# A change to a kernel

A Trainium2 kernel in Tile for eight cores. Each change is traced through the code before it is run; then its result is given, and at the end why.

## The inputs

From the reference program:

~~~python
D_MODEL = 1024
BATCH = 1
SEQ = 1024
DEPTH = 1
PLE_DIM = 256
WIDTH_A = 1024
CONV_A = 3
WIDTH_B = 1024
CONV_B = 31
N_GROUPS = 4
EXPERTS_PER_GROUP = 8
N_EXPERTS = N_GROUPS * EXPERTS_PER_GROUP
TOP_K_IN_GROUP = 2
D_EXPERT = 512
ROW_BLOCK = 128
EPS = 1e-6
IN_COLS = 3 * WIDTH_A + 2 * WIDTH_B + 2 * D_MODEL
kernel_name = "hybrid_conv_conformer_hiermoe_ple"
_drawn_inputs = setup_float32
def setup_float32(seed: int = 0) -> dict:
    key = jax.random.key(0)
    ks = jax.random.split(key, 32)
    n = lambda k, shape, s: jax.random.normal(k, shape, jnp.float32) * s
    L, D = DEPTH, D_MODEL
    return {
        "x": n(ks[0], (BATCH, SEQ, D), 1.0),
        "p": n(ks[1], (DEPTH, BATCH, SEQ, PLE_DIM), 1.0),
        "mix_norm_g": 1.0 + n(ks[2], (L, D), 0.02),
        "w_in": n(ks[3], (L, D, IN_COLS), D ** -0.5),
        "conv_a_w": n(ks[4], (L, CONV_A, WIDTH_A), CONV_A ** -0.5),
        "w_out_a": n(ks[5], (L, WIDTH_A, D), WIDTH_A ** -0.5),
        "conv_b_w": n(ks[6], (L, CONV_B, WIDTH_B), CONV_B ** -0.5),
        "conv_b_b": n(ks[7], (L, WIDTH_B), 0.02),
        "ln_b_g": 1.0 + n(ks[8], (L, WIDTH_B), 0.02),
        "ln_b_b": n(ks[9], (L, WIDTH_B), 0.02),
        "w_out_b": n(ks[10], (L, WIDTH_B, D), WIDTH_B ** -0.5),
        "b_gate": n(ks[11], (L, 2 * D), 0.02),
        "w_o": n(ks[12], (L, D, D), D ** -0.5),
        "ffn_norm_g": 1.0 + n(ks[13], (L, D), 0.02),
        "w_router_group": n(ks[14], (L, D, N_GROUPS), D ** -0.5),
        "b_router_group": n(ks[15], (L, N_GROUPS), 0.01),
        "w_router_expert": n(ks[16], (L, D, N_EXPERTS), D ** -0.5),
        "b_router_expert": n(ks[17], (L, N_EXPERTS), 0.01),
        "w_exp_gate": n(ks[18], (L, N_EXPERTS, D, D_EXPERT), D ** -0.5),
        "w_exp_up": n(ks[19], (L, N_EXPERTS, D, D_EXPERT), D ** -0.5),
        "w_exp_down": n(ks[20], (L, N_EXPERTS, D_EXPERT, D), D_EXPERT ** -0.5),
        "ple_norm_g": 1.0 + n(ks[21], (L, D), 0.02),
        "w_ple_gate": n(ks[22], (L, D, D), D ** -0.5),
        "w_ple_proj": n(ks[23], (L, PLE_DIM, D), PLE_DIM ** -0.5),
        "final_norm_g": 1.0 + n(ks[24], (D,), 0.02),
    }
def setup_float32(seed=0):
    import zlib
    import numpy as np
    out = dict(_drawn_inputs(seed))
    spreads = {}
    factors = {'conv_b_b': 3.19,
     'ln_b_g': 4.443,
     'ln_b_b': 10.896,
     'b_gate': 4.237,
     'b_router_group': 64.0,
     'b_router_expert': 20.176,
     'ple_norm_g': 64.0,
     'final_norm_g': 8.122,
     'ffn_norm_g': 3.361}
    for name, (base, spread) in spreads.items():
        noise = np.random.default_rng([zlib.crc32(name.encode()), seed]).standard_normal(out[name].shape)
        drawn = base * np.exp(spread * noise) if base else spread * noise
        out[name] = __import__('jax').numpy.asarray(drawn.astype(out[name].dtype))
    for name, factor in factors.items():
        out[name] = (out[name] * factor).astype(out[name].dtype)
    return out
def setup_inputs():
    return {k: jnp.asarray(v).astype(jnp.bfloat16) for k, v in setup_float32(0).items()}
~~~

## The kernel

This version passes the check below. Lines that stand in the diff are not repeated here, as marked.

~~~python
import concourse.bass as bass
# ... lines 2 to 7 stand in the diff
ACTF = mybir.ActivationFunctionType
AX = mybir.AxisListType
GROUPS = [list(range(8))]
MESH8 = ("core_a", "core_b", "hbm")
def input_shard_spec():
    return {
        "p": (None, None, MESH8, None),
        "conv_a_w": (None, None, MESH8),
        "conv_b_w": (None, None, MESH8),
        "conv_b_b": (None, MESH8),
    }
def kernel(tc, ins, outs):
    nc = tc.nc
    out = outs[0]
    V, S, G, PE = nc.vector, nc.scalar, nc.gpsimd, nc.tensor
    pid = nc.partition_id()
    from contextlib import ExitStack
    es = ExitStack()
    with es:
        const = es.enter_context(tc.sbuf_pool(name="const", bufs=1))
        big = es.enter_context(tc.sbuf_pool(name="big", bufs=1))
        act = es.enter_context(tc.sbuf_pool(name="act", bufs=1))
        work = es.enter_context(tc.sbuf_pool(name="work", bufs=2))
        es2 = ExitStack()
        early = es2.enter_context(tc.sbuf_pool(name="early", bufs=1))
        ps = es.enter_context(tc.psum_pool(name="ps", bufs=3))
        psa = es.enter_context(tc.psum_pool(name="psa", bufs=1))
        dram = es.enter_context(tc.tile_pool(name="dram", bufs=1, space=bass.MemoryType.DRAM))
        x_d = ins["x"]
        idf = const.tile([128, 128], F32, name="idf")
        G.memset(idf[:], 0.0)
        G.affine_select(out=idf[:], in_=idf[:], compare_op=ALU.not_equal, fill=1.0, base=0,
                        pattern=[[-1, 128]], channel_multiplier=1)
        idb = const.tile([128, 128], BF, name="idb")
        V.tensor_copy(out=idb[:], in_=idf[:])
        onesf = const.tile([128, 128], F32, name="onesf")
# ... lines 44 to 49 stand in the diff
        nc.scalar.dma_start(out=prg[:], in_=ins["mix_norm_g"][0, :].rearrange("(k p) -> k p", p=128))
        xall = big.tile([128, 8, 1024], BF, name="xall", tag="S2")
        xt = [xall[:, b, :] for b in range(8)]
        win = big.tile([128, 7, 8, 128], BF, name="win", tag="S3")
        w_in = ins["w_in"]
        def load_x(b):
            nc.sync.dma_start(out=xt[b], in_=x_d[0, b * 128:(b + 1) * 128, :])
        def load_w(part):
            nc.sync.dma_start(
                out=win[:, part, :, :],
                in_=w_in[0, :, bass.ds(pid * 128 + part * 1024, 128)].rearrange("(k p) c -> p k c", p=128))
        for b in range(4):
            load_x(b)
        load_w(4)
# ... lines 64 to 70 stand in the diff
        prm = const.tile([32, 128], BF, name="prm")
        nc.vector.memset(prm[:], 0.0)
        nc.gpsimd.dma_start(out=prm[0:3, :], in_=ins["conv_a_w"][0, :, :])
        nc.gpsimd.dma_start(out=prm[3:4, :], in_=ins["conv_b_b"][:, :])
        nc.gpsimd.dma_start(out=prm[6:14, :], in_=ins["ln_b_g"][0, :].rearrange("(k p) -> k p", p=128))
        nc.gpsimd.dma_start(out=prm[14:22, :], in_=ins["ln_b_b"][0, :].rearrange("(k p) -> k p", p=128))
        nc.sync.dma_start(out=prm[4:5, :], in_=ins["b_gate"][:, bass.ds(pid * 128, 128)])
        nc.sync.dma_start(out=prm[5:6, :], in_=ins["b_gate"][:, bass.ds(pid * 128 + 1024, 128)])
        for part in (1, 2, 0, 5, 6):
            load_w(part)
        wbig = {}
        for n, tg_ in (("w_out_b", "S4"), ("w_out_a", "S5"), ("w_o", "S6")):
            wbig[n] = big.tile([128, 8, 1024], BF, name=n, tag=tg_)
            for q in range(2):
                nc.sync.dma_start(out=wbig[n][:, 4 * q:4 * q + 4, :], in_=ins[n][0, q * 512:(q + 1) * 512, :].rearrange("(k p) c -> p k c", p=128))
        wpp = act.tile([128, 2, 1024], BF, name="wpp")
        nc.sync.dma_start(out=wpp[:], in_=ins["w_ple_proj"][0, :, :].rearrange("(k p) c -> p k c", p=128))
        xown = act.tile([128, 1024], BF, name="xown")
        nc.sync.dma_start(out=xown[:], in_=x_d[0, bass.ds(pid * 128, 128), :])
        pown = act.tile([128, 256], BF, name="pown")
        nc.sync.dma_start(out=pown[:], in_=ins["p"][0, 0, :, :])
        wr = const.tile([128, 8, 36], BF, name="wr")
        nc.gpsimd.dma_start(out=wr[:, :, 0:4], in_=ins["w_router_group"][0, :, :].rearrange("(k p) c -> p k c", p=128))
        nc.gpsimd.dma_start(out=wr[:, :, 4:36], in_=ins["w_router_expert"][0, :, :].rearrange("(k p) c -> p k c", p=128))
# ... lines 95 to 100 stand in the diff
        nc.gpsimd.dma_start(out=gple[:], in_=ins["ple_norm_g"][0:1, :].broadcast_to((128, 1024)))
        gfin = const.tile([128, 1024], BF, name="gfin")
        nc.gpsimd.dma_start(out=gfin[:], in_=ins["final_norm_g"][:].unsqueeze(0).broadcast_to((128, 1024)))
        pq_ = ps.tile([128, 8], BF, name="pq_", tag="tp")
        PE.transpose(pq_[:], prg[:], idb[0:8, 0:8])
        gmix = const.tile([128, 8], F32, name="gmix")
        V.tensor_copy(out=gmix[:], in_=pq_[:])
        def rstd_of(ss, name, n=1):
            ms = work.tile([128, n], F32, name=name + "m", tag=f"ms{n}")
            V.tensor_scalar(out=ms[:], in0=ss, scalar1=1.0 / 1024, scalar2=1e-6, op0=ALU.mult, op1=ALU.add)
            r = work.tile([128, n], F32, name=name + "r", tag=f"rs{n}")
            G.tensor_tensor(out=r[:], in0=ms[:], in1=neghalf[:].broadcast_to((128, n)), op=ALU.pow)
            return r
        hhi = big.tile([128, 8, 1024], F16, name="hhi", tag="S0")
        hlo = big.tile([128, 8, 1024], F16, name="hlo", tag="S1")
        Rb = early.tile([128, 1024], F32, name="Rb")
        for hf in range(2):
            hs = slice(hf * 512, (hf + 1) * 512)
            for k in range(8):
                tp = ps.tile([128, 512], BF, name="tp", tag="tp")
                for b in range(4):
                    PE.transpose(tp[:, b * 128:(b + 1) * 128], xall[:, hf * 4 + b, k * 128:(k + 1) * 128], idb[:])
                S.activation(out=hhi[:, k, hs], in_=tp[:], func=ACTF.Copy, scale=gmix[:, k:k + 1])
                V.scalar_tensor_tensor(out=hlo[:, k, hs], in0=tp[:], scalar=gmix[:, k:k + 1],
                                       in1=hhi[:, k, hs], op0=ALU.mult, op1=ALU.subtract)
            ss = work.tile([128, 4], F32, name="ssx")
            for b in range(4):
                sq = work.tile([128, 1024], BF, name="sq", tag="w2k", bufs=5)
                if b % 2 == 0:
                    S.activation(out=sq[:], in_=xt[hf * 4 + b], func=ACTF.Square, accum_out=ss[:, b:b + 1])
                else:
                    V.scalar_tensor_tensor(out=sq[:], in0=xt[hf * 4 + b], scalar=1.0, in1=xt[hf * 4 + b],
                                           op0=ALU.mult, op1=ALU.mult, accum_out=ss[:, b:b + 1])
# ... lines 134 to 140 stand in the diff
        pp = ps.tile([128, 32], BF, name="pp", tag="tp")
        PE.transpose(pp[:], prm[:], idb[0:32, 0:32])
        par = const.tile([128, 32], F32, name="par")
        V.tensor_copy(out=par[:], in_=pp[:])
# ... lines 145 to 151 stand in the diff
            PE.transpose(pw[:, c, :], cro[:, c, :, :].rearrange("m j i -> m (j i)"), idb[0:8, 0:8])
        wst = const.tile([128, 4, 8], BF, name="wst")
        V.tensor_copy(out=wst[:], in_=pw[:])
        dmask = const.tile([128, 32], F32, name="dmask")
        V.tensor_reduce(out=dmask[:], in_=idf[:].rearrange("p (j i) -> p i j", i=32), axis=AX.X, op=ALU.add)
        ws = early.tile([128, 4, 8, 32], F16, name="ws")
        V.scalar_tensor_tensor(out=ws[:].rearrange("p c m i -> p (c m) i"),
                               in0=wst[:].rearrange("p c m -> p (c m)").unsqueeze(2).broadcast_to((128, 32, 32)), scalar=0.5,
                               in1=dmask[:].unsqueeze(1).broadcast_to((128, 32, 32)), op0=ALU.mult, op1=ALU.mult)
        UW = 1056
        u2 = early.tile([128, 2, UW + 4], F16, name="u2", tag="u2")
        V.memset(u2[:, :, 0:30], 0.0)
        V.memset(u2[:, :, 1054:UW + 4], 0.0)
        us_ = big.tile([128, 4, 2, UW], F16, name="us_", tag="S2")
        sendA = early.tile([128, 8, 128], F32, name="sendA", tag="sA")
        sendG = early.tile([128, 8, 2, 128], F32, name="sendG")
        sendB = early.tile([128, 8, 128], F32, name="sendB", tag="sB")
        s = early.tile([128, 1026], F32, name="s", tag="s")
        V.memset(s[:, 0:2], 0.0)
        def proj(part, h, tag="mm"):
            p_ = ps.tile([128, 512], F32, name=f"pj{part}", tag=tag, bufs=3)
            for k in range(8):
                PE.matmul(p_[:], win[:, part, k, :], hhi[:, k, h * 512:(h + 1) * 512], start=(k == 0), stop=False)
                PE.matmul(p_[:], win[:, part, k, :], hlo[:, k, h * 512:(h + 1) * 512], start=False, stop=(k == 7))
            return p_
        def scaled(p_, h, name):
            t = work.tile([128, 512], F32, name=name, tag="w2k", bufs=5)
            V.tensor_tensor(out=t[:], in0=p_[:], in1=Rb[:, h * 512:(h + 1) * 512], op=ALU.mult)
            return t
        for h in range(2):
            us = slice(30 + h * 512, 30 + (h + 1) * 512)
            th = scaled(proj(4, h), h, "th")
            S.activation(out=th[:], in_=th[:], func=ACTF.Tanh, scale=0.5)
            tv = scaled(proj(3, h), h, "tv")
            V.scalar_tensor_tensor(out=tv[:], in0=th[:], scalar=1.0, in1=tv[:], op0=ALU.add, op1=ALU.mult)
            S.activation(out=u2[:, 0, us], in_=tv[:], func=ACTF.Copy)
            V.tensor_tensor(out=u2[:, 1, us], in0=tv[:], in1=u2[:, 0, us], op=ALU.subtract)
        for c in range(4):
            for j in range(4):
                nc.sync.dma_start(out=us_[32 * j:32 * j + 32, c, :, :], in_=u2[32 * c:32 * c + 32, :, j:j + UW])
        for h in range(2):
            acs = scaled(proj(1, h), h, "acs")
            V.tensor_tensor(out=acs[:], in0=acs[:], in1=Rb[:, h * 512:(h + 1) * 512], op=ALU.mult)
            pax = proj(2, h)
            V.tensor_tensor(out=s[:, 2 + h * 512:2 + (h + 1) * 512], in0=acs[:], in1=pax[:], op=ALU.mult)
        for h in range(2):
            pc = ps.tile([128, 512], F32, name="pc", tag="mm", bufs=3)
            for m in range(8):
                for q in range(2):
                    for c in range(4):
                        o = h * 512 + 4 * m
                        PE.matmul(pc[32 * c:32 * c + 32, :], ws[:, c, m, :], us_[:, c, q, o:o + 512],
                                  start=(m == 0 and q == 0), stop=(m == 7 and q == 1))
            S.activation(out=sendB[:, 4 * h:4 * h + 4, :], in_=pc[:].rearrange("p (b t) -> p b t", t=128),
                         func=ACTF.Identity, bias=par[:, 3:4])
        def a2a(dst, src, pat):
            with tc.collective(replica_groups=GROUPS, shared_outs=[dst], sems=1) as cc:
                (rs,) = cc.sems
                inc = cc.remote_dma_broadcast_einops(dst, src, remote_sem=rs, rearrange=pat)
                cc.wait_inc(rs, 16, acquire=[dst])
        def allgather(dst, src, pat):
            with tc.collective(replica_groups=GROUPS, shared_outs=[dst], sems=1) as cc:
                (rs,) = cc.sems
                cc.remote_dma_broadcast_einops(dst, src, remote_sem=rs, repeat=pat)
                cc.wait_inc(rs, 16, acquire=[dst])
        recvA = early.tile([128, 8, 128], F32, name="recvA")
        recvG = early.tile([128, 8, 2, 128], F32, name="recvG")
        recvB = early.tile([128, 8, 128], F32, name="recvB")
        a2a(recvB[:], sendB[:], "R P S F -> S P R F")
        for h in range(2):
            c1 = work.tile([128, 512], F32, name="c1", tag="w2k", bufs=5)
            V.tensor_scalar(out=c1[:], in0=s[:, 2 + h * 512:2 + h * 512 + 512], scalar1=par[:, 2:3], scalar2=None, op0=ALU.mult)
            V.scalar_tensor_tensor(out=c1[:], in0=s[:, 1 + h * 512:1 + h * 512 + 512], scalar=par[:, 1:2], in1=c1[:],
                                   op0=ALU.mult, op1=ALU.add)
            V.scalar_tensor_tensor(out=c1[:], in0=s[:, h * 512:h * 512 + 512], scalar=par[:, 0:1], in1=c1[:],
                                   op0=ALU.mult, op1=ALU.add)
            tb = scaled(proj(0, h), h, "tb")
            V.tensor_tensor(out=sendA[:, 4 * h:4 * h + 4, :], in0=c1[:].rearrange("p (b t) -> p b t", t=128),
                            in1=tb[:].rearrange("p (b t) -> p b t", t=128), op=ALU.mult)
        a2a(recvA[:], sendA[:], "R P S F -> S P R F")
        for h in range(2):
            for j in range(2):
                tg = scaled(proj(5 + j, h), h, "tg")
# ... lines 235 to 240 stand in the diff
            S.activation(out=hi[:], in_=src, func=ACTF.Copy)
            V.tensor_tensor(out=lo[:], in0=src, in1=hi[:], op=ALU.subtract)
            return hi, lo
        def ymat(w, hi, lo, hb):
            py = ps.tile([128, 4, 128], F32, name="py", tag="mm", bufs=3)
            for db in range(4):
                for r in range(8):
                    wsl = wbig[w][:, r, (hb * 4 + db) * 128:(hb * 4 + db + 1) * 128]
                    PE.matmul(py[:, db, :], wsl, hi[:, r, :], start=(r == 0), stop=False)
                    PE.matmul(py[:, db, :], wsl, lo[:, r, :], start=False, stop=(r == 7))
            return py
        uh = early.tile([128, 8, 128], F16, name="ucth", tag="sph", bufs=2)
        S.activation(out=uh[:], in_=recvB[:], func=ACTF.Copy)
# ... lines 254 to 260 stand in the diff
        sqb = early.tile([128, 8, 128], F32, name="sqb", tag="sB")
        S.activation(out=sqb[:], in_=dd[:], func=ACTF.Square)
# ... lines 263 to 271 stand in the diff
        for r in range(8):
            S.activation(out=ubf[:, r, :], in_=dd[:, r, :], func=ACTF.Silu, scale=par[:, LNG + r:LNG + r + 1], bias=par[:, LNB + r:LNB + r + 1])
        uh, ul = split(ubf[:], "ub")
        yb = early.tile([128, 8, 128], F32, name="yb", tag="s")
        for hb in range(2):
            py = ymat("w_out_b", uh, ul, hb)
            S.activation(out=yb[:, hb * 4:hb * 4 + 4, :], in_=py[:], func=ACTF.Copy)
        sah, sal = split(recvA[:], "sa")
        mg = early.tile([128, 8, 128], F32, name="mg", tag="sA")
        for hb in range(2):
            hb4 = slice(hb * 4, hb * 4 + 4)
            V.scalar_tensor_tensor(out=yb[:, hb4, :], in0=recvG[:, hb4, 1, :], scalar=1.0, in1=yb[:, hb4, :], op0=ALU.add, op1=ALU.mult)
            py = ymat("w_out_a", sah, sal, hb)
            V.scalar_tensor_tensor(out=mg[:, hb4, :], in0=recvG[:, hb4, 0, :], scalar=1.0, in1=py[:], op0=ALU.add, op1=ALU.mult)
            V.tensor_tensor(out=mg[:, hb4, :], in0=mg[:, hb4, :], in1=yb[:, hb4, :], op=ALU.add)
        mh, ml = split(mg[:], "mg")
        x2 = act.tile([128, 1024], F32, name="x2")
        for h in range(2):
            po = ps.tile([128, 512], F32, name="po", tag="mm", bufs=3)
            for r in range(8):
                PE.matmul(po[:], mh[:, r, :], wbig["w_o"][:, r, h * 512:(h + 1) * 512], start=(r == 0), stop=False)
# ... lines 293 to 315 stand in the diff
            PE.matmul(pr[:], h2T[:, k, :], wrf[:, k, :], start=(k == 0), stop=(k == 7))
        lg = work.tile([128, 36], F32, name="lg")
        V.tensor_tensor(out=lg[:], in0=pr[:], in1=brb[:], op=ALU.add)
        gm = work.tile([128, 1], F32, name="gm")
        V.reduce_max(out=gm[:], in_=lg[:, 0:4], axis=AX.X)
        ngm = work.tile([128, 1], F32, name="ngm")
        V.tensor_scalar(out=ngm[:], in0=gm[:], scalar1=-1.0, scalar2=None, op0=ALU.mult)
        eg = work.tile([128, 4], F32, name="eg")
        gs = work.tile([128, 1], F32, name="gs")
        S.activation(out=eg[:], in_=lg[:, 0:4], func=ACTF.Exp, bias=ngm[:], accum_out=gs[:])
        pen = work.tile([128, 4], F32, name="pen")
        V.tensor_scalar(out=pen[:], in0=lg[:, 0:4], scalar1=gm[:], scalar2=-1e30, op0=ALU.is_lt, op1=ALU.mult)
        el = work.tile([128, 4, 8], F32, name="el")
        V.tensor_tensor(out=el[:], in0=lg[:, 4:36].rearrange("p (g e) -> p g e", e=8),
                        in1=pen[:].unsqueeze(2).broadcast_to((128, 4, 8)), op=ALU.add)
        elf = el[:].rearrange("p g e -> p (g e)")
        t8 = work.tile([128, 8], F32, name="t8")
        V.max(out=t8[:], in_=elf)
        nv1 = work.tile([128, 1], F32, name="nv1")
        V.tensor_scalar(out=nv1[:], in0=t8[:, 0:1], scalar1=-1.0, scalar2=None, op0=ALU.mult)
        ex = work.tile([128, 32], F32, name="ex")
        S.activation(out=ex[:], in_=elf, func=ACTF.Exp, bias=nv1[:])
        wm = work.tile([128, 32], F32, name="wm")
        den = work.tile([128, 1], F32, name="den")
        V.scalar_tensor_tensor(out=wm[:], in0=elf, scalar=t8[:, 1:2], in1=ex[:], op0=ALU.is_ge, op1=ALU.mult, accum_out=den[:])
        V.tensor_tensor(out=den[:], in0=den[:], in1=gs[:], op=ALU.mult)
        V.reciprocal(out=den[:], in_=den[:])
# ... lines 343 to 405 stand in the diff
            PE.transpose(tpp[:, k, :], pown[:, k * 128:(k + 1) * 128], idb[:])
        pT = act.tile([128, 2, 128], BF, name="pT")
        V.tensor_copy(out=pT[:], in_=tpp[:])
        for h in range(2):
            pq = ps.tile([128, 512], F32, name="pq", tag="mm")
            for k in range(2):
                PE.matmul(pq[:], pT[:, k, :], wpp[:, k, h * 512:(h + 1) * 512], start=(k == 0), stop=(k == 1))
            pg = ps.tile([128, 512], F32, name="pgg", tag="tp")
            for k in range(8):
                PE.matmul(pg[:], hpT[:, k, :], wbig["w_ple_gate"][:, k, h * 512:(h + 1) * 512], start=(k == 0), stop=(k == 7))
            tg = work.tile([128, 512], F32, name="tg", tag="w2k", bufs=5)
            S.activation(out=tg[:], in_=pg[:], func=ACTF.Tanh, scale=0.5)
            V.scalar_tensor_tensor(out=tg[:], in0=tg[:], scalar=1.0, in1=pq[:], op0=ALU.add, op1=ALU.mult)
# ... lines 419 to 427 stand in the diff
        nc.sync.dma_start(out=out[0, :, :].rearrange("(r p) f -> p r f", p=128), in_=oall[:])
~~~

## The check

Each version is built for the chip and then run in the instruction-level simulator with its race detector on. The run must end, and the outputs must be finite and agree with the reference within bounds. A version can fail by a data race, a semaphore race, a deadlock, NaN or inf, wrong values, a read of memory that it has not written, or a refusal by the build. The simulator fills memory that was never written with NaN and refuses most reads of bytes that still belong to an earlier tile. Tile gives a tile its slot at its first write; tiles of one tag take their slots in the order in which the code first writes them, while other ready work may be reordered; a deadlock over slots is found when the kernel is built. The race detector takes semaphore waits and drains, with what follows from them, as order. Queue order serves between TensorE's matmuls and transposes, except in the row-tile case below; on another engine it does not order a compute instruction's write after an earlier compute instruction's read, whatever the distance. It also counts as data races, when nothing orders them, two engines on one PSUM bank and 32-partition quadrant, reads included; two matmuls from different row tiles of one tiling mode into one bank and quadrant; and two Pool instructions in which different Q7 cores both read or both write the same 16 partitions, the cores being counted from each operand's start partition. A wait on an engine's compute instruction covers its earlier compute instructions. Most reads of SBUF or PSUM bytes last written under another tensor's name are refused, padding included.

## Change 1, to the kernel above

~~~diff
--- before.py
+++ after.py
@@ -2,6 +2,7 @@
 import concourse.tile as tile
 from concourse import mybir
 F32 = mybir.dt.float32
+I32 = mybir.dt.int32
 F16 = mybir.dt.float16
 BF = mybir.dt.bfloat16
 ALU = mybir.AluOpType
@@ -44,6 +45,20 @@
         V.memset(onesf[:], 1.0)
         onesh = const.tile([128, 128], F16, name="onesh")
         V.memset(onesh[:], 1.0)
+        onesb = const.tile([128, 128], BF, name="onesb")
+        V.memset(onesb[:], 1.0)
+        upb = const.tile([128, 128], BF, name="upb")
+        G.affine_select(out=upb[:], in_=onesb[:], compare_op=ALU.is_ge, fill=0.0, base=0,
+                        pattern=[[1, 128]], channel_multiplier=-1)
+        iot = const.tile([128, 512], F16, name="iot")
+        G.iota(iot[:], pattern=[[1, 512]], base=0, channel_multiplier=0, allow_small_or_imprecise_dtypes=True)
+        V.memset(iot[:, 511:512], -5000.0)
+        tok1 = const.tile([128, 8], F32, name="tok1")
+        G.iota(tok1[:], pattern=[[128, 8]], base=1, channel_multiplier=1, allow_small_or_imprecise_dtypes=True)
+        Hd = dram.tile([1024, 1024], BF, name="Hd")
+        Yd = dram.tile([1024, 1024], BF, name="Yd")
+        zt = work.tile([128, 1024], BF, name="zt", tag="w2k", bufs=5)
+        V.memset(zt[:], 0.0)
         neghalf = const.tile([128, 1], F32, name="neghalf")
         V.memset(neghalf[:], -0.5)
         prg = const.tile([8, 128], BF, name="prg")
@@ -64,7 +79,7 @@
         load_w(3)
         for b in range(4, 8):
             load_x(b)
-        crow = const.tile([8, 4, 128], BF, name="crow")
+        crow = early.tile([8, 4, 128], BF, name="crow")
         nc.vector.memset(crow[:], 0.0)
         nc.gpsimd.dma_start(out=crow[0:7, :, :], in_=ins["conv_b_w"][0, 0:28, :].rearrange("(m j) c -> m j c", j=4))
         nc.gpsimd.dma_start(out=crow[7:8, 0:3, :], in_=ins["conv_b_w"][0:1, 28:31, :])
@@ -95,6 +110,7 @@
         brb = const.tile([128, 36], BF, name="brb")
         nc.gpsimd.dma_start(out=brb[:, 0:4], in_=ins["b_router_group"][0:1, :].broadcast_to((128, 4)))
         nc.gpsimd.dma_start(out=brb[:, 4:36], in_=ins["b_router_expert"][0:1, :].broadcast_to((128, 32)))
+        nc.gpsimd.dma_start(out=Yd[:].rearrange("(b p) n -> p b n", p=128), in_=zt[:].unsqueeze(1).broadcast_to((128, 8, 1024)))
         gff = const.tile([128, 1024], BF, name="gff")
         nc.gpsimd.dma_start(out=gff[:], in_=ins["ffn_norm_g"][0:1, :].broadcast_to((128, 1024)))
         gple = const.tile([128, 1024], BF, name="gple")
@@ -134,7 +150,7 @@
             r = rstd_of(ss[:], "x", 4)
             pb = ps.tile([128, 512], F32, name="pb", tag="tp")
             for b in range(4):
-                dg = work.tile([128, 128], F32, name="dg")
+                dg = work.tile([128, 128], F32, name="dg", bufs=2)
                 V.tensor_scalar(out=dg[:], in0=idf[:], scalar1=r[:, b:b + 1], scalar2=None, op0=ALU.mult)
                 PE.matmul(pb[:, b * 128:(b + 1) * 128], onesf[:], dg[:], start=True, stop=True)
             S.activation(out=Rb[:, hs], in_=pb[:], func=ACTF.Copy)
@@ -145,7 +161,7 @@
         hbias = const.tile([128, 2], F32, name="hbias")
         V.tensor_scalar(out=hbias[:], in0=par[:, 4:6], scalar1=0.5, scalar2=None, op0=ALU.mult)
         LNG, LNB = 6, 14
-        cro = const.tile([8, 4, 4, 32], BF, name="cro")
+        cro = early.tile([8, 4, 4, 32], BF, name="cro")
         V.tensor_copy(out=cro[:], in_=crow[:].rearrange("m j (c i) -> m c j i", c=4))
         pw = ps.tile([128, 4, 8], BF, name="pw", tag="tp")
         for c in range(4):
@@ -235,6 +251,12 @@
                 S.activation(out=sendG[:, 4 * h:4 * h + 4, j, :], in_=tg[:].rearrange("p (b t) -> p b t", t=128),
                              func=ACTF.Tanh, scale=0.5, bias=hbias[:, j:j + 1])
         a2a(recvG[:].rearrange("p r i t -> p r (i t)"), sendG[:].rearrange("p r i t -> p r (i t)"), "R P S F -> S P R F")
+        wgu, wdn = [], []
+        for e in range(4):
+            wt = big.tile([128, 2, 8, 512], BF, name=f"wgu{e}", tag=f"S{(2, 3, 0, 1)[e]}")
+            for j, n in enumerate(("w_exp_gate", "w_exp_up")):
+                nc.sync.dma_start(out=wt[:, j], in_=ins[n][0, bass.ds(pid + 8 * e, 1), :, :].rearrange("o (k p) c -> p (o k) c", p=128))
+            wgu.append(wt)
         def split(src, nm):
             hi = early.tile([128, 8, 128], F16, name=nm + "h", tag="sph", bufs=2)
             lo = early.tile([128, 8, 128], F16, name=nm + "l", tag="spl", bufs=2)
@@ -254,7 +276,7 @@
         pm = psa.tile([128, 128], F32, name="pm", tag="ln")
         for r in range(8):
             PE.matmul(pm[:], onesh[:], uh[:, r, :], start=(r == 0), stop=(r == 7))
-        mu = work.tile([128, 128], F32, name="mu")
+        mu = work.tile([128, 128], F32, name="mu", bufs=1)
         V.tensor_scalar(out=mu[:], in0=pm[:], scalar1=1.0 / 1024, scalar2=None, op0=ALU.mult)
         dd = early.tile([128, 8, 128], F32, name="dd", tag="u2")
         V.tensor_tensor(out=dd[:], in0=recvB[:], in1=mu[:].unsqueeze(1).broadcast_to((128, 8, 128)), op=ALU.subtract)
@@ -263,9 +285,9 @@
         pv = psa.tile([128, 128], F32, name="pv", tag="ln")
         for r in range(8):
             PE.matmul(pv[:], onesf[:], sqb[:, r, :], start=(r == 0), stop=(r == 7))
-        var = work.tile([128, 128], F32, name="var")
+        var = work.tile([128, 128], F32, name="var", bufs=1)
         V.tensor_scalar(out=var[:], in0=pv[:], scalar1=1.0 / 1024, scalar2=1e-6, op0=ALU.mult, op1=ALU.add)
-        rsb = work.tile([128, 128], F32, name="rsb")
+        rsb = work.tile([128, 128], F32, name="rsb", bufs=1)
         G.tensor_tensor(out=rsb[:], in0=var[:], in1=neghalf[:].broadcast_to((128, 128)), op=ALU.pow)
         V.tensor_tensor(out=dd[:], in0=dd[:], in1=rsb[:].unsqueeze(1).broadcast_to((128, 8, 128)), op=ALU.mult)
         ubf = early.tile([128, 8, 128], F32, name="ubf", tag="sB")
@@ -293,23 +315,28 @@
                 PE.matmul(po[:], ml[:, r, :], wbig["w_o"][:, r, h * 512:(h + 1) * 512], start=False, stop=(r == 7))
             V.scalar_tensor_tensor(out=x2[:, h * 512:(h + 1) * 512], in0=po[:], scalar=0.5, in1=xown[:, h * 512:(h + 1) * 512],
                                    op0=ALU.mult, op1=ALU.add)
+        for q in range(2):
+            wt = big.tile([128, 2, 4, 1024], BF, name=f"wdn{q}", tag=f"S{4 + q}")
+            for j in range(2):
+                nc.sync.dma_start(out=wt[:, j], in_=ins["w_exp_down"][0, bass.ds(pid + 8 * (2 * q + j), 1), :, :].rearrange("o (k p) c -> p (o k) c", p=128))
+            wdn.append(wt)
         es2.close()
         late = es.enter_context(tc.sbuf_pool(name="late", bufs=1))
-        junk = late.tile([128, 1024], BF, name="junk", tag="E2")
+        junk = late.tile([128, 1024], BF, name="junk", tag="hE", bufs=2)
         ss2 = work.tile([128, 1], F32, name="ss2")
         S.activation(out=junk[:], in_=x2[:], func=ACTF.Square, accum_out=ss2[:])
         r2 = rstd_of(ss2[:], "f")
-        h2 = late.tile([128, 1024], F32, name="h2", tag="A4")
+        h2 = late.tile([128, 1024], F32, name="h2", tag="ah", bufs=2)
         V.scalar_tensor_tensor(out=h2[:], in0=x2[:], scalar=r2[:], in1=gff[:], op0=ALU.mult, op1=ALU.mult)
-        h2T = late.tile([128, 8, 128], F32, name="h2T", tag="B4")
-        h2Tb = late.tile([128, 8, 128], BF, name="h2Tb")
+        h2b = late.tile([128, 1024], BF, name="h2b", tag="oh")
+        S.activation(out=h2b[:], in_=h2[:], func=ACTF.Copy)
+        h2T = late.tile([128, 8, 128], F32, name="h2T", tag="ah", bufs=2)
         for hb in range(2):
             tq = ps.tile([128, 4, 128], F32, name="tq", tag="mm")
             for k in range(4):
                 PE.transpose(tq[:, k, :], h2[:, (hb * 4 + k) * 128:(hb * 4 + k + 1) * 128], idf[:])
             V.tensor_copy(out=h2T[:, hb * 4:hb * 4 + 4, :], in_=tq[:])
-            S.activation(out=h2Tb[:, hb * 4:hb * 4 + 4, :], in_=tq[:], func=ACTF.Copy)
-        wrf = const.tile([128, 8, 36], F32, name="wrf")
+        wrf = late.tile([128, 8, 36], F32, name="wrf")
         V.tensor_copy(out=wrf[:], in_=wr[:])
         pr = ps.tile([128, 36], F32, name="pr", tag="mm")
         for k in range(8):
@@ -343,63 +370,151 @@
         Gw = act.tile([128, 8, 4], F32, name="Gw")
         V.tensor_scalar(out=Gw[:].rearrange("p e g -> p g e"), in0=wm[:].rearrange("p (g e) -> p g e", e=8),
                         scalar1=den[:], scalar2=None, op0=ALU.mult)
-        h2all = big.tile([128, 8, 1024], BF, name="h2all", tag="S6")
         Gall = act.tile([128, 8, 4], F32, name="Gall")
-        allgather(h2all[:], h2Tb[:].rearrange("p k t -> p (k t)"), "R p f -> S p R f")
         a2a(Gall[:], Gw[:], "R P S F -> S P R F")
-        h2v = h2all[:].rearrange("p r (k t) -> p r k t", t=128)
-        part_d = dram.tile([1024, 1024], BF, name="part_d")
-        acc = [late.tile([128, 1024], F32, name=f"acc{b}") for b in range(4)]
-        for h in range(2):
-          for e in range(4):
-            wgu = big.tile([128, 2, 8, 512], BF, name="wgu", tag=f"S{e}")
-            wg, wu = wgu[:, 0], wgu[:, 1]
-            wd = big.tile([128, 4, 1024], BF, name="wd", tag=f"S{4+e%2}")
-            nc.sync.dma_start(out=wg, in_=ins["w_exp_gate"][0, bass.ds(pid + 8 * e, 1), :, :].rearrange("o (k p) c -> p (o k) c", p=128))
-            nc.sync.dma_start(out=wu, in_=ins["w_exp_up"][0, bass.ds(pid + 8 * e, 1), :, :].rearrange("o (k p) c -> p (o k) c", p=128))
-            nc.sync.dma_start(out=wd[:], in_=ins["w_exp_down"][0, bass.ds(pid + 8 * e, 1), :, :].rearrange("o (k p) c -> p (o k) c", p=128))
-            if True:
-                ahT = late.tile([128, 4, 512], BF, name="ahT", bufs=2)
+        allgather(Hd[:], h2b[:], "R p f -> S (R p) f")
+        Mgb = work.tile([128, 4, 8], BF, name="Mgb")
+        V.tensor_scalar(out=Mgb[:], in0=Gall[:].rearrange("p b g -> p g b"), scalar1=0.0, scalar2=None, op0=ALU.is_gt)
+        Mf = Mgb[:].rearrange("p g b -> p (g b)")
+        ptot = ps.tile([128, 32], F32, name="ptot", tag="tp")
+        PE.matmul(ptot[:], onesb[:], Mf, start=True, stop=True)
+        ppre = ps.tile([128, 32], F32, name="ppre", tag="tp")
+        PE.matmul(ppre[:], upb[:], Mf, start=True, stop=True)
+        tot = work.tile([128, 32], F32, name="tot")
+        V.tensor_copy(out=tot[:], in_=ptot[:])
+        incl = work.tile([128, 32], F32, name="incl")
+        V.tensor_tensor_scan(out=incl[:], data0=onesf[:, 0:32], data1=tot[:], initial=0.0, op0=ALU.mult, op1=ALU.add)
+        excl = work.tile([128, 32], F32, name="excl")
+        V.tensor_tensor(out=excl[:], in0=incl[:], in1=tot[:], op=ALU.subtract)
+        NCH = 3
+        ivf = work.tile([1, 2, NCH, 4], F32, name="ivf")
+        iv = act.tile([1, 2 * NCH * 4 + 1], I32, name="iv")
+        for c in range(NCH):
+            for w_, src in ((0, excl[0:1, 0:32:8]), (1, incl[0:1, 7:32:8])):
+                V.tensor_scalar(out=ivf[:, w_, c, :], in0=src, scalar1=-511.0 * c, scalar2=0.0, op0=ALU.add, op1=ALU.max)
+        V.tensor_scalar(out=ivf[:], in0=ivf[:], scalar1=511.0, scalar2=None, op0=ALU.min)
+        V.tensor_tensor(out=ivf[:, 1], in0=ivf[:, 1], in1=ivf[:, 0], op=ALU.subtract)
+        V.tensor_scalar(out=ivf[:, 1], in0=ivf[:, 1], scalar1=1.0, scalar2=None, op0=ALU.max)
+        V.tensor_copy(out=iv[:, 0:24], in_=ivf[:].rearrange("p w c g -> p (w c g)"))
+        V.tensor_copy(out=iv[:, 24:25], in_=incl[0:1, 31:32])
+        slot = work.tile([128, 8], F32, name="slot")
+        V.tensor_tensor(out=excl[:], in0=excl[:], in1=ppre[:], op=ALU.add)
+        V.tensor_tensor(out=excl[:], in0=excl[:], in1=Mf, op=ALU.mult)
+        V.tensor_reduce(out=slot[:], in_=excl[:].rearrange("p (g b) -> p b g", g=4), axis=AX.X, op=ALU.add)
+        V.tensor_scalar(out=slot[:], in0=slot[:], scalar1=-1.0, scalar2=None, op0=ALU.add)
+        gsum = work.tile([128, 8], F32, name="gsum")
+        V.tensor_reduce(out=gsum[:], in_=Gall[:], axis=AX.X, op=ALU.add)
+        vals = work.tile([128, 8, 4], F16, name="vals")
+        V.tensor_copy(out=vals[:, :, 0], in_=tok1[:])
+        V.tensor_copy(out=vals[:, :, 1], in_=gsum[:])
+        V.tensor_tensor(out=vals[:, :, 2], in0=gsum[:], in1=vals[:, :, 1], op=ALU.subtract)
+        ET = mybir.EngineType
+        hTs = late.tile([128, 8, 1024], BF, name="hTs")
+        V.memset(hTs[:, :, 512:1024], 0.0)
+        Pm = [ps.tile([128, 512], F32, name=f"Pm{q}", tag="mm") for q in range(3)]
+        Pm += [psa.tile([128, 512], F32, name=f"Pl{q}", tag="ln" if q == 0 else "ln2") for q in range(2)]
+        SG = [work.tile([128, 512], F32, name=f"SG{q}", tag="w2k", bufs=5) for q in range(3)]
+        for t_ in Pm + SG:
+            V.memset(t_[:], 0.0)
+        cnt = [0, 0]
+        def pbank():
+            cnt[0] += 1
+            return Pm[cnt[0] % 5]
+        yTs = big.tile([128, 8, 1024], BF, name="yTs", tag="S6")
+        def chunk(c):
+            slc = slot
+            if c:
+                slc = work.tile([128, 8], F32, name="slc")
+                V.tensor_scalar(out=slc[:], in0=slot[:], scalar1=-511.0 * c, scalar2=None, op0=ALU.add)
+            oh = late.tile([128, 8, 512], F16, name="oh", tag="oh")
+            for b in range(8):
+                V.tensor_scalar(out=oh[:, b, :], in0=iot[:], scalar1=slc[:, b:b + 1], scalar2=None, op0=ALU.is_equal)
+            pi = ps.tile([128, 4, 4], F32, name="pi", tag="tp")
+            for i in range(4):
+                for b in range(8):
+                    PE.matmul(pi[:, i, 0:3], oh[:, b, i * 128:(i + 1) * 128], vals[:, b, 0:3], start=(b == 0), stop=(b == 7))
+            idxs = work.tile([128, 4], I32, name="idxs")
+            V.tensor_scalar(out=idxs[:], in0=pi[:, :, 0], scalar1=-1.0, scalar2=None, op0=ALU.add)
+            idxg = work.tile([128, 4], I32, name="idxg")
+            V.tensor_scalar(out=idxg[:], in0=pi[:, :, 0], scalar1=-1.0, scalar2=0.0, op0=ALU.add, op1=ALU.max)
+            wsl = work.tile([128, 4], F32, name="wsl")
+            V.tensor_copy(out=wsl[:], in_=pi[:, :, 1])
+            V.tensor_tensor(out=wsl[:], in0=wsl[:], in1=pi[:, :, 2], op=ALU.add)
+            _, vn = nc.values_load_multi_w_load_instructions(iv[0:1, 12 + 4 * c:16 + 4 * c], engines=[ET.PE, ET.Activation], min_val=1, max_val=511)
+            _, vb = nc.values_load_multi_w_load_instructions(iv[0:1, 4 * c:4 * c + 4], engines=[ET.DVE, ET.Activation], min_val=0, max_val=511)
+            for i in range(4):
+                rw = late.tile([128, 1024], BF, name="rw", tag="rw", bufs=4)
+                G.indirect_dma_start(out=rw[:], out_offset=None, in_=Hd[:, :],
+                                     in_offset=bass.IndirectOffsetOnAxis(ap=idxg[:, i:i + 1], axis=0))
+                tpx = ps.tile([128, 8, 128], BF, name="tpx", tag="tp")
+                for k in range(8):
+                    PE.transpose(tpx[:, k, :], rw[:, k * 128:(k + 1) * 128], idb[:])
+                if i % 2 == 0:
+                    V.tensor_copy(out=hTs[:, :, i * 128:(i + 1) * 128], in_=tpx[:])
+                else:
+                    S.activation(out=hTs[:, :, i * 128:(i + 1) * 128], in_=tpx[:], func=ACTF.Copy)
+            pes = [PE.shape_register(g) for g in range(4)]
+            acs_ = [S.shape_register(g) for g in range(4)]
+            for g in range(4):
+                PE.move_shape([pes[g]], [[(1, vn[g])]])
+                S.move_shape([acs_[g]], [[(1, vn[g])]])
+            for g in range(4):
+                hE = late.tile([128, 8, 512], BF, name="hE", tag="hE", bufs=2)
+                V.tensor_copy(out=hE[:], in_=hTs[:, :, bass.ds(vb[g], 512)])
+                ah = late.tile([128, 4, 512], BF, name="ah", tag="ah", bufs=2)
                 for ft in range(4):
-                    pg = ps.tile([128, 512], F32, name="pg", tag="mm")
+                    pg = pbank()
                     for k in range(8):
-                        PE.matmul(pg[:], wg[:, k, ft * 128:(ft + 1) * 128], h2v[:, 4 * h:4 * h + 4, k, :], start=(k == 0), stop=(k == 7))
-                    sg = work.tile([128, 512], F32, name="sg", tag="w2k", bufs=5)
-                    S.activation(out=sg[:], in_=pg[:], func=ACTF.Silu)
-                    pu = ps.tile([128, 512], F32, name="pu", tag="tp")
+                        PE.matmul(pg[:].shape_from_register(pes[g]), wgu[g][:, 0, k, ft * 128:(ft + 1) * 128],
+                                  hE[:, k, :].shape_from_register(pes[g]), start=(k == 0), stop=(k == 7))
+                    sg = SG[ft % 3]
+                    S.activation(out=sg[:].shape_from_register(acs_[g]), in_=pg[:].shape_from_register(acs_[g]), func=ACTF.Silu)
+                    pu = pbank()
                     for k in range(8):
-                        PE.matmul(pu[:], wu[:, k, ft * 128:(ft + 1) * 128], h2v[:, 4 * h:4 * h + 4, k, :], start=(k == 0), stop=(k == 7))
-                    V.tensor_tensor(out=ahT[:, ft, :], in0=sg[:], in1=pu[:], op=ALU.mult)
-                for tb in range(4):
-                    b = h * 4 + tb
-                    for dh in range(2):
-                        pd = ps.tile([128, 512], F32, name="pd", tag="mm")
-                        for ft in range(4):
-                            PE.matmul(pd[:], ahT[:, ft, tb * 128:(tb + 1) * 128], wd[:, ft, dh * 512:(dh + 1) * 512], start=(ft == 0), stop=(ft == 3))
-                        if e == 0:
-                            V.tensor_scalar(out=acc[b % 4][:, dh * 512:(dh + 1) * 512], in0=pd[:], scalar1=Gall[:, b, e:e + 1], scalar2=None, op0=ALU.mult)
-                        else:
-                            V.scalar_tensor_tensor(out=acc[b % 4][:, dh * 512:(dh + 1) * 512], in0=pd[:], scalar=Gall[:, b, e:e + 1],
-                                                   in1=acc[b % 4][:, dh * 512:(dh + 1) * 512], op0=ALU.mult, op1=ALU.add)
-          for b in range(4 * h, 4 * h + 4):
-            ob = work.tile([128, 1024], BF, name="ob", tag="w2k", bufs=5)
-            S.activation(out=ob[:], in_=acc[b % 4][:], func=ACTF.Copy)
-            nc.sync.dma_start(out=part_d[b * 128:(b + 1) * 128, :], in_=ob[:])
-        ymoe = late.tile([128, 1024], BF, name="ymoe")
+                        PE.matmul(pu[:].shape_from_register(pes[g]), wgu[g][:, 1, k, ft * 128:(ft + 1) * 128],
+                                  hE[:, k, :].shape_from_register(pes[g]), start=(k == 0), stop=(k == 7))
+                    V.tensor_tensor(out=ah[:, ft, :], in0=sg[:], in1=pu[:], op=ALU.mult)
+                for db in range(8):
+                    py = pbank()
+                    for ft in range(4):
+                        PE.matmul(py[:].shape_from_register(pes[g]), wdn[g // 2][:, g % 2, ft, db * 128:(db + 1) * 128],
+                                  ah[:, ft, :].shape_from_register(pes[g]), start=(ft == 0), stop=(ft == 3))
+                    if db % 2 == 0:
+                        V.tensor_copy(out=yTs[:, db, bass.ds(vb[g], 512)], in_=py[:])
+                    else:
+                        S.activation(out=yTs[:, db, bass.ds(vb[g], 512)], in_=py[:], func=ACTF.Copy)
+            for i in range(4):
+                tpo = ps.tile([128, 8, 128], BF, name="tpo", tag="tp")
+                for k in range(8):
+                    PE.transpose(tpo[:, k, :], yTs[:, k, i * 128:(i + 1) * 128], idb[:])
+                yr = late.tile([128, 1024], BF, name="yr", tag="rw", bufs=4)
+                if i % 2 == 0:
+                    V.tensor_scalar(out=yr[:], in0=tpo[:].rearrange("p k t -> p (k t)"), scalar1=wsl[:, i:i + 1], scalar2=None, op0=ALU.mult)
+                else:
+                    S.activation(out=yr[:], in_=tpo[:].rearrange("p k t -> p (k t)"), func=ACTF.Copy, scale=wsl[:, i:i + 1])
+                G.indirect_dma_start(out=Yd[:, :], out_offset=bass.IndirectOffsetOnAxis(ap=idxs[:, i:i + 1], axis=0),
+                                     in_=yr[:], in_offset=None, bounds_check=1023, oob_is_err=False)
+        chunk(0)
+        total = nc.values_load(iv[0:1, 24:25], min_val=0, max_val=1024)
+        with tc.If(total > 511):
+            chunk(1)
+            chunk(2)
+        ymoe = late.tile([128, 1024], BF, name="ymoe", tag="oh")
         from concourse.kernels.custom_comms.mesh import tile_mesh_reducescatter_device
-        tile_mesh_reducescatter_device(tc, ymoe[:], part_d[:], "R (S p) n -> S p n", replica_groups=GROUPS)
-        wbig["w_ple_gate"] = big.tile([128, 8, 1024], BF, name="wpleg", tag="S6")
+        tile_mesh_reducescatter_device(tc, ymoe[:], Yd[:], "R (S p) n -> S p n", replica_groups=GROUPS)
+        wbig["w_ple_gate"] = big.tile([128, 8, 1024], BF, name="wpleg", tag="S2")
         nc.sync.dma_start(out=wbig["w_ple_gate"][:], in_=ins["w_ple_gate"][0, :, :].rearrange("(k p) c -> p k c", p=128))
         V.tensor_tensor(out=x2[:], in0=x2[:], in1=ymoe[:], op=ALU.add)
         ss3 = work.tile([128, 1], F32, name="ss3")
+        junk = late.tile([128, 1024], BF, name="junk", tag="hE", bufs=2)
         S.activation(out=junk[:], in_=x2[:], func=ACTF.Square, accum_out=ss3[:])
         r3 = rstd_of(ss3[:], "p")
-        hp = late.tile([128, 1024], BF, name="hp", tag="C2")
+        hp = late.tile([128, 1024], BF, name="hp", tag="rw", bufs=4)
         V.scalar_tensor_tensor(out=hp[:], in0=x2[:], scalar=r3[:], in1=gple[:], op0=ALU.mult, op1=ALU.mult)
         tp3 = ps.tile([128, 8, 128], BF, name="tp3", tag="tp")
         for k in range(8):
             PE.transpose(tp3[:, k, :], hp[:, k * 128:(k + 1) * 128], idb[:])
-        hpT = late.tile([128, 8, 128], BF, name="hpT", tag="D2")
+        hpT = late.tile([128, 8, 128], BF, name="hpT", tag="rw", bufs=4)
         V.tensor_copy(out=hpT[:], in_=tp3[:])
         tpp = ps.tile([128, 2, 128], BF, name="tpp", tag="tp")
         for k in range(2):
@@ -419,9 +534,10 @@
             V.scalar_tensor_tensor(out=x2[:, h * 512:(h + 1) * 512], in0=tg[:], scalar=0.5, in1=x2[:, h * 512:(h + 1) * 512],
                                    op0=ALU.mult, op1=ALU.add)
         ss4 = work.tile([128, 1], F32, name="ss4")
+        junk = late.tile([128, 1024], BF, name="junk", tag="hE", bufs=2)
         S.activation(out=junk[:], in_=x2[:], func=ACTF.Square, accum_out=ss4[:])
         r4 = rstd_of(ss4[:], "o")
-        ofin = late.tile([128, 1024], BF, name="ofin", tag="C2")
+        ofin = late.tile([128, 1024], BF, name="ofin", tag="rw", bufs=4)
         V.scalar_tensor_tensor(out=ofin[:], in0=x2[:], scalar=r4[:], in1=gfin[:], op0=ALU.mult, op1=ALU.mult)
         oall = big.tile([128, 8, 1024], BF, name="oall", tag="S0")
         allgather(oall[:], ofin[:], "R p f -> S p R f")
~~~

### Trace

1. Hunks in order.
   - Constants: `onesb`, `upb`, `iot`, `tok1`, `zt` (tag `w2k`), DRAM tiles `Hd` and `Yd`.
   - `crow` and `cro` move from `const` to `early`.
   - `Yd` is filled from `zt` by a Pool-queue DMA.
   - `dg` has `bufs=2`; `mu`, `var`, `rsb` have `bufs=1`.
   - `wgu0..3` load into S2, S3, S0, S1; `wdn0..1` into S4, S5.
   - The late pool is retagged (`hE`, `ah`, `oh`, `rw`); `h2b` is new.
   - The dense expert loop becomes prefix sums, `chunk(c)` with gather, register-shaped matmuls and scatter, and an `If`.
   - The tail uses `Yd`; `wpleg` goes to S2.

2. Constants. `upb` keeps 1 where i − p >= 0, so as lhsT it sums rows p <= i, an inclusive prefix. `iot` is 0..510 with −5000 at 511, exact in fp16. `tok1[p,b]` = 128b + p + 1, at most 1024, also exact. The `V.memset` on `iot` follows the Pool iota on the same tile, and Tile generates that semaphore.

3. Zero fill. `zt` is written by `V.memset(zt[:], 0.0)` before the DMA reads it. The destination names each Yd row once, and the repeated source is legal. Later scatters write the same tile `Yd`, so Tile orders them after the fill.

4. Weight prefetch. Are the slots free? S2 holds `us_`, last read by the `pc` matmuls; S3 `win` and S0/S1 `hhi`/`hlo` are last read by `proj(5 + j, h)`. The new writes stand after all of them in code. `wdn` takes S4/S5 after `ymat` used `w_out_b` and `w_out_a`. `wgu` is 2·8·512·2 = 16384 bytes and `wdn` 2·4·1024·2 = 16384. The tag orders show no cycle.

5. SBUF, in bytes.
   - big: S2 is 4·2·1056·2 = 16896, six others at 16384, 115200 in all.
   - late: hE 16384, ah 8192, oh 8192, wrf 1152, hTs 16384, rw 8192: 58496. early is about 57496, with crow and cro added, and is closed before late opens.
   - const: about 10848. act: wpp 4096, xown 2048, pown 512, x2 4096, Gw, Gall and iv 128 each, pT 512: 11648.
   - work: w2k 10240, dg 1024, mu/var/rsb 1536, small tiles in two buffers about 3712: 16512.
   
   The sum is 212704 against about 212,800 (about 208 KiB). It fits by only about 100 bytes if small tiles pad to 32 bytes and the unseen lines add nothing. The margin is narrow and depends on exact padding, so this place stays a risk.

6. PSUM. `ps` has tags tp and mm at 3 banks each, `psa` has ln and the new ln2: 8 banks. `Pm` takes all three mm slots after `pr`, `tq` and earlier tiles are done. Inside `chunk` only tp tiles are allocated. The next mm tile is `pq`, after the last `Pm` use. No mm tile is needed while Pm lives, so there is no slot deadlock.

7. Routing. A token has nonzero gates in one group only, through `pen`; hence a core sees it for at most one of its four experts `pid + 8g`. `Gall[p,b,g]` has b as source rank. `Mf` column is 8g + b. The scan computes 1·state + tot, giving inclusive totals. For a token of column j, slot = excl[j] + prefix − 1; the reduction over g adds zeros elsewhere. A token not served gets −1, which matches no `iot` entry. The `excl` overwrite comes after the `ivf` reads in code, and Tile keeps that WAR.

8. Register values. `ivf[:,0]` is start − 511c clipped to 0..511; `ivf[:,1]` becomes end − start, at least 1. Layout w, c, g puts counts at 12 + 4c, as loaded. Example: starts 0, 64, 130, 190, total 256 gives vb 0, 64, 130, 190 and vn 64, 66, 60, 66. For c = 1 with total 256 the starts clip to 0 and vn to 1. With total 511, slots 0..510 all fit chunk 0 and `total > 511` is false. Total 1024 needs three chunks: 511, 511, 2. Bounds `min_val`/`max_val` hold.

9. Index recovery. `oh` is fp16 and so is `vals`. Each slot column has at most one match, so `pi[:,i,0]` is token + 1 or 0. Four groups share a bank, each `start` issued only after the previous group finished; the Trainium skill's PSUM page says first_mm clears bits and leaves data, so earlier columns survive. `pi[:, :, 3]` is never read. Empty slots give idxg 0 and idxs −1, with `wsl` 0.

10. Does −1 in the scatter hit row 1023? `bounds_check=1023, oob_is_err=False` is the guard; it drops −1 if the check treats it as out of range. The Trainium skill does not say. Valid indices are unique within a scatter because slots are unique. Successive scatters write the same tile `Yd` and are ordered by Tile.

11. Dynamic shapes. Are unwritten columns read? `ah` takes full `sg` and `pu`: SG and all five Pm were memset to 0 over 512 columns. hTs 512..1023 is zeroed, 0..511 filled by four transposes, and vb + 512 <= 1023. A full `py` copy carries stale finite columns past vn. First trip: g = 0 has vb 0, so yTs 0..511 is all written. g = 1 overwrites from 64, g = 2 from 130, last g = 3 from 190, so each valid slot keeps its own expert's value. The stale tail falls on slots with `wsl` 0, finite times zero. Column 511 never matches a token.

12. Engines of the registers: `pes` on PE with vn on PE, `acs_` on Activation with vn there, vb on DVE and Activation, which are the two engines indexing with it. Bank rotation: pg and pu alternate through five banks, so the Silu read of a bank precedes its rewrite five allocations later; that is the same tile, so Tile serialises it and the bank accesses.

13. Operands. `V.tensor_tensor(out=ah..., in0=sg, in1=pu)` has one PSUM input; so have `wsl` with `pi` and `excl` with `ppre`. `tpx` is 8·128·2 = 2048 bytes, one bank, and is bf16 like its source. Pool touches no PSUM; its DMAs are on SBUF and DRAM.

14. Gather. `Hd` rows are R·128 + p, filled by the acquired allgather, matching token ids. The rounding of y to bf16 in yTs is one extra step against the fp32 accumulator; each core serves a token once, so the change is small. In the tail, `wpleg` waits for wgu0's last reader after the `If`, and each `junk` is allocated anew.

15. No certain fault was found. The riskiest new access is the register-sized write of `sg`/`pu` followed by a full-width read, closed by `for t_ in Pm + SG: V.memset(t_[:], 0.0)`. Behind it stand the close SBUF total, which would be refused at build, and the negative scatter index. The forecast is a pass.

Verdict before the run: it passes the check (chance of passing: 70 in 100).

### Result

The version passed the check.

## Why change 1 passed

A near version read memory that it had not written, or went out of bounds:

~~~text
concourse.bass_interp.WorkerFailure: Worker process crashed during simulation: 1 (exit code 1), 2 (exit code 1), 3 (exit code 1), 4 (exit code 1), 5 (exit code 1), 6 (exit code 1), 7 (exit code 1), 8 (exit code 1)
Worker 1 raised RuntimeError: Attempt to read data for sbuf tensor sg_1569 (id: 152) accessed memory that's potentially conflicting with
- c1_750 (line 238, id: 81)
(The other workers' errors are in this exception's `raised`, and on stderr.)
~~~

From that version to this one:

~~~diff
--- before.py
+++ after.py
@@ -412,4 +412,13 @@
         hTs = late.tile([128, 8, 1024], BF, name="hTs")
         V.memset(hTs[:, :, 512:1024], 0.0)
+        Pm = [ps.tile([128, 512], F32, name=f"Pm{q}", tag="mm") for q in range(3)]
+        Pm += [psa.tile([128, 512], F32, name=f"Pl{q}", tag="ln" if q == 0 else "ln2") for q in range(2)]
+        SG = [work.tile([128, 512], F32, name=f"SG{q}", tag="w2k", bufs=5) for q in range(3)]
+        for t_ in Pm + SG:
+            V.memset(t_[:], 0.0)
+        cnt = [0, 0]
+        def pbank():
+            cnt[0] += 1
+            return Pm[cnt[0] % 5]
         yTs = big.tile([128, 8, 1024], BF, name="yTs", tag="S6")
         def chunk(c):
@@ -455,11 +464,11 @@
                 ah = late.tile([128, 4, 512], BF, name="ah", tag="ah", bufs=2)
                 for ft in range(4):
-                    pg = ps.tile([128, 512], F32, name="pg", tag="mm")
+                    pg = pbank()
                     for k in range(8):
                         PE.matmul(pg[:].shape_from_register(pes[g]), wgu[g][:, 0, k, ft * 128:(ft + 1) * 128],
                                   hE[:, k, :].shape_from_register(pes[g]), start=(k == 0), stop=(k == 7))
-                    sg = work.tile([128, 512], F32, name="sg", tag="w2k", bufs=5)
+                    sg = SG[ft % 3]
                     S.activation(out=sg[:].shape_from_register(acs_[g]), in_=pg[:].shape_from_register(acs_[g]), func=ACTF.Silu)
-                    pu = ps.tile([128, 512], F32, name="pu", tag="mm")
+                    pu = pbank()
                     for k in range(8):
                         PE.matmul(pu[:].shape_from_register(pes[g]), wgu[g][:, 1, k, ft * 128:(ft + 1) * 128],
@@ -467,5 +476,5 @@
                     V.tensor_tensor(out=ah[:, ft, :], in0=sg[:], in1=pu[:], op=ALU.mult)
                 for db in range(8):
-                    py = ps.tile([128, 512], F32, name="pd", tag="mm")
+                    py = pbank()
                     for ft in range(4):
                         PE.matmul(py[:].shape_from_register(pes[g]), wdn[g // 2][:, g % 2, ft, db * 128:(db + 1) * 128],
~~~

The place that could most easily break is `V.tensor_tensor(out=ah[:, ft, :], in0=sg[:], in1=pu[:], op=ALU.mult)`. It reads 512 columns, while the Silu and the matmuls before it write only `vn[g]` columns through `shape_from_register`. The load sets `max_val=511`, so at least column 511 stays unwritten on every trip. The `py` copies read full width in the same way.

In this version `for t_ in Pm + SG: V.memset(t_[:], 0.0)` writes all 512 columns of five PSUM tiles and three `SG` tiles once, under the names that are read later. `pbank()` and `SG[ft % 3]` reuse those same tiles, so a short write leaves only zeros or finite older values past `vn[g]`. In `ah` those columns are not read, because the matmuls on `ah` are register-shaped too. In `yTs` they are overwritten by the next expert's `bass.ds(vb[g], 512)` write, meet `wsl` 0, or lie past column 511, where no transpose reads.

The near version took a new `sg` from `w2k` on each trip. Its message names `sg_1569` against `c1_750`: `c1` has that tag, and its bytes past the short write were never rewritten as `sg`. The reading instruction is not named, but the full-width multiply is the only one in the code that reads `sg`. The fresh `pg`, `pu` and `pd` tiles were short-written too, but no message names them.

The rule is the check's: most reads of SBUF or PSUM bytes last written under another tensor's name are refused.

The trace in hindsight. Step 11 decided it: it set the full reads of `sg`, `pu` and `py` against the register-sized writes and closed them with the memsets. 

Step 5's total recounts to 212704 bytes, but rests on a padding assumption and leaves out whatever the unprinted reduce-scatter helper may allocate; every line marked as left out stands in the diff. The build settles that the kernel fits. Step 10 left open whether index −1 is dropped under `bounds_check=1023, oob_is_err=False`; the pass shows only that the simulator does not refuse the index. A −1 that landed on row 1023 would write zeros to that one row, and the check's bounds are not printed, so the pass alone does not prove that it is dropped; the chip is not run.

To carry over. When a change writes a tile through a register-sized shape but reads it at full width, check that the same tile, not a fresh one of the same tag, was written over its whole width beforehand.
